# A change to a kernel

A Trainium2 kernel in raw Bass. Each change is traced through the code before it is run; then its result is given, and at the end why.

## The inputs

From the reference program:

~~~python
D_MODEL = 1024
BATCH = 1
SEQ = 256
DEPTH = 2
DN_HEADS = 8
DN_HEAD_DIM = 128
DN_WIDTH = DN_HEADS * DN_HEAD_DIM
DN_CONV = 4
DN_CHUNK = 64
SWA_Q_HEADS = 16
SWA_KV_HEADS = 2
SWA_HEAD_DIM = 64
SWA_GROUP = SWA_Q_HEADS // SWA_KV_HEADS
SWA_WIDTH = SWA_Q_HEADS * SWA_HEAD_DIM
SWA_KV_WIDTH = SWA_KV_HEADS * SWA_HEAD_DIM
WINDOW = 128
SWA_BLOCK = 128
ROPE_THETA = 500000.0
ROPE_DIM = SWA_HEAD_DIM // 4
D_FF = 2816
FFN_CONV = 3
EPS = 1e-6
IN_SIZES = (3 * DN_WIDTH, DN_WIDTH, DN_HEADS, DN_HEADS, SWA_WIDTH, SWA_KV_WIDTH, SWA_KV_WIDTH, D_MODEL, D_MODEL)
IN_TOTAL = 4 * DN_WIDTH + 2 * DN_HEADS + SWA_WIDTH + 2 * SWA_KV_WIDTH + 2 * D_MODEL
ATT_HEADS = 8
ATT_HEAD_DIM = 64
ATT_WIDTH = ATT_HEADS * ATT_HEAD_DIM
IDX_HEADS = 4
IDX_DIM = 64
TOPK_MAX = 256
Q_BLOCK = 128
M_HEADS = 4
M_HEAD_DIM = 128
M_WIDTH = M_HEADS * M_HEAD_DIM
CHUNK = 128
CONV_K = 4
ROPE_THETA_2 = 10000.0
_drawn_inputs = setup_inputs
def setup_inputs(seed=0):
    out = dict(first_inputs(seed))
    for name, value in second_inputs(seed + 1).items():
        if name != "x":
            out[name + "_2"] = value
    return out
def setup_inputs(seed=0):
    import zlib
    import numpy as np
    out = dict(_drawn_inputs(seed))
    spreads = {}
    factors = {'norm_mix': 2.865,
     'dn_norm': 3.683,
     'swa_q_norm': 8.0,
     'swa_k_norm': 8.0,
     'ffn_conv_b': 3.102,
     'ffn1_norm_2': 4.249,
     'mix_norm_2': 2.928,
     'conv_b_2': 25.696,
     'q_norm_2': 8.0,
     'k_norm_2': 8.0,
     'm_norm_2': 6.422,
     'ffn2_norm_2': 6.161}
    for name, (base, spread) in spreads.items():
        noise = np.random.default_rng([zlib.crc32(name.encode()), seed]).standard_normal(out[name].shape)
        drawn = base * np.exp(spread * noise) if base else spread * noise
        out[name] = jnp.asarray(drawn.astype(out[name].dtype))
    for name, factor in factors.items():
        out[name] = (out[name] * factor).astype(out[name].dtype)
    return out
~~~

## The kernel

This version passes the check below. Parts that the changes do not touch are left out, as marked.

~~~python
from contextlib import ExitStack
import numpy as np
import concourse.bass as bass
from concourse import mybir
F32 = mybir.dt.float32
I32 = mybir.dt.int32
ALU = mybir.AluOpType
ACT = mybir.ActivationFunctionType
AXX = mybir.AxisListType.X
P = 128
T = 256
D = 1024
KT = D // P
LAYERS = 2
DFF = 2816
FT = DFF // P
FP = FT // 2
# ... lines 18 to 21 left out
NS = 3
# ... lines 23 to 32 left out
COL_EPS, COL_QS, COL_INV, COL_HPI, COL_ONE, COL_KS = range(6)
# ... lines 34 to 74 left out
V_ROWS = (67, 96, 88, 70)
# ... lines 76 to 92 stand in the diff
        for kind, n in (("aq", 2), ("qi", 1), ("qk", 4), ("vm", 2), ("om", 2), ("out", 4)):
            out.extend((kind, l, i) for i in range(n))
        ffn("g2", "u2", "d2", l)
    return out
def build(nc, a, out):
# ... lines 98 to 103 stand in the diff
            return ctx.enter_context(nc.sbuf_tensor(name, list(shape), dt))
        bank = [ctx.enter_context(nc.psum_tensor(f"bank{i}", [P, 512], F32)) for i in range(8)]
        L, B = bank[0:2], bank[2:8]
        LV = [b[:, :].rearrange("p (m t) -> p m t", m=2) for b in L]
# ... lines 108 to 111 left out
        vcol = sb("vcol", P, 8, P)
        heads = sb("heads", P, R_ALL)
        nea = sb("nea", P, 16)
        ccol = sb("ccol", P, KT)
# ... lines 116 to 118 left out
        sinr = sb("sinr", P, T)
        lnb = sb("lnb", P, T)
# ... lines 121 to 127 stand in the diff
        kd = sb("kd", P, 2, T)
        vtok = sb("vtok", P, 2, P)
        small = sb("small", P, 512)
        def ar(at, *shape):
            n = int(np.prod(shape))
            v = arena[:, at:at + n]
            if len(shape) == 2:
                return v.rearrange("p (a b) -> p a b", a=shape[0])
            if len(shape) == 3:
                return v.rearrange("p (a b c) -> p a b c", a=shape[0], b=shape[1])
            return v
        qkv = ar(0, 24, T)
        QM, LL, LO = ar(6144, 4, 4, P), ar(8192, 4, 4, P), ar(10240, 4, 4, P)
        Y, YT, W = ar(12288, 4, 4, P), ar(14336, 4, 4, P), ar(16384, 4, 4, P)
        KX, VX, QD = ar(18432, 4, 4, P), ar(20480, 4, 4, P), ar(22528, 2, 4, P)
        U, S1, WT, oT = ar(8192, 4, 4, P), ar(14336, 2, 4, P), ar(16384, 2, 4, P), ar(10240, HD, T)
        OSQ, ORV = ar(12288, 4, 512), ar(14336, 4, 512)
        CV, EV, SV, RV = ar(12288, 2, 512), ar(13312, 2, 512), ar(14336, 2, 512), ar(15360, 2, 512)
# ... lines 146 to 152 stand in the diff
        hid = ar(0, FT, T)
        FA, FB, FC = ar(5632, 2, 512), ar(6656, 2, 512), ar(7680, 2, 512)
        mrg, yb = ar(0, KT, T), ar(2048, KT, T)
        qkm = ar(0, KT, T)
# ... lines 157 to 161 left out
        IX, IW, IM = zf[:, 0:384], zf[:, 384:768], zf[:, 768:1152]
        IT = zf[:, 1152:1920].rearrange("p (a b) -> p a b", a=2)
# ... lines 164 to 174 left out
        def col(i):
            return K[:, C_COL + i:C_COL + i + 1]
        ident, ones = k(C_IDENT), k(C_ONES)
# ... lines 178 to 184 left out
        def sem(name):
            return ctx.enter_context(nc.semaphore(name))
        inputs_landed = sem("inputs_landed")
        output_stored = sem("output_stored")
# ... lines 189 to 194 stand in the diff
        winv_done = sem("winv_done")
# ... lines 196 to 217 left out
        squares_ready = sem("squares_ready")
# ... lines 219 to 225 stand in the diff
        d_coef = sem("d_coef")
# ... lines 227 to 234 left out
        rows_max = sem("rows_max")
# ... lines 236 to 242 stand in the diff
        m_columns = sem("m_columns")
# ... lines 244 to 250 left out
        index_read = sem("index_read")
# ... lines 252 to 258 stand in the diff
        d_exp = sem("d_exp")
        w_copied = sem("w_copied")
        in_copied = sem("in_copied")
        out_factor = sem("out_factor")
        rope_factor = sem("rope_factor")
# ... lines 264 to 270 stand in the diff
        m_factor = sem("m_factor")
        head_squared = sem("head_squared")
# ... lines 273 to 277 left out
        w_landed = [ctx.enter_context(nc.semaphore(f"weights_landed{i}")) for i in range(NS)]
# ... lines 279 to 287 stand in the diff
            if kind in ("s1", "s2"):
                return in_copied, INC[key]
# ... lines 290 to 299 left out
            if kind == "out":
                return x_done, X0["out", l] + i + 1
            if kind == "ua":
# ... lines 303 to 309 stand in the diff
            if key[0] in ("s1", "s2", "swq", "z", "ga", "gb", "aq", "qi", "vm", "om"):
# ... lines 311 to 314 left out
        def slot(q):
            return ring[q % NS]
        wname = dict(ua="w_up", ul="w_up", g1="ffn1_w_gate_2", u1="ffn1_w_up_2", g2="ffn2_w_gate_2", u2="ffn2_w_up_2",
                     ud="w_down", d1="ffn1_w_down_2", d2="ffn2_w_down_2", ada="w_ada", dno="w_dn_out", swo="w_swa_out",
                     wo="w_o", out="w_out_2")
# ... lines 320 to 324 left out
        landed = {}
        total = [0] * NS
        for q, (kind, _, _) in enumerate(chunks):
# ... lines 328 to 330 left out
        def _(sp):
# ... lines 332 to 358 left out
                load(hrow[0:1, at:at + n], a[name].rearrange("(o l) n -> o (l n)", o=1))
# ... lines 360 to 366 stand in the diff
                    dst = s[:, :].rearrange("p (t n) -> p t n", t=KT)
                    for at, c0, n in (S1_COLS if kind == "s1" else S2_COLS):
                        sp.dma_start(dst[:, :, at:at + n], w[:, :, c0:c0 + n]).then_inc(w_landed[q % NS], 16)
                    continue
                if kind in ("ud", "d1", "d2"):
                    w = a[wname[kind]][l].rearrange("(t p) n -> p t n", p=P)
                    sp.dma_start(s[:, 0:2 * D].rearrange("p (t n) -> p t n", t=2), w[:, 2 * i:2 * i + 2, :]).then_inc(w_landed[q % NS], 16)
# ... lines 374 to 387 left out
        def _(pe):
            mm, tr = nc.tensor.matmul, nc.tensor.transpose
            cnt = dict(rs=0, rp=0, sc=0, pt=0, pv=0, lot=0)
            def arrive(key):
                q = Q[key]
                pe.wait_ge(w_landed[q % NS], landed[q])
                if key in R and R[key] >= 2:
                    pe.wait_ge(*release(by_turn[R[key] - 2]))
                return slot(q)[:, 0:2 * D].rearrange("p (t n) -> p t n", t=KT)
            def linear(key, rhs, norm=None):
                w = arrive(key)
                o = LV[R[key] % 2]
                for m in range(2):
                    for t in range(KT):
                        if norm is not None and m == 0:
                            pe.wait_ge(norm_ready, KT * norm + t + 1)
                        last = mm(o[:, m, :], w[:, t, m * P:(m + 1) * P], rhs[:, t, :], start=(t == 0), stop=(t == KT - 1))
# ... lines 405 to 412 stand in the diff
                for tt in range(2):
# ... lines 414 to 448 left out
            def attention(nh, qt, g_of, v_of):
# ... lines 450 to 479 left out
                for lot in range(nh // 4):
# ... lines 481 to 485 left out
                    for h4 in range(4):
                        if h4 < 3:
                            turn(cnt["lot"] % 2, h4 + 1)
# ... lines 489 to 498 stand in the diff
                    w = slot(q)[:, 0:2 * D].rearrange("p (t n) -> p t n", t=2)
                    for t in range(2):
                        for m in range(KT):
                            last = mm(B[m // 2][:, (m % 2) * T:(m % 2) * T + T], w[:, t, m * P:(m + 1) * P], hid[:, 2 * i + t, :],
                                      start=(i == 0 and t == 0 and m % 2 == 0), stop=(i == FP - 1 and t == 1),
                                      skip_group_check=True)
                    last.then_inc(chunk_multiplied, 1)
# ... lines 506 to 512 left out
            mm(B[2][:, T:2 * T], ones[0:1, :], posf[0:1, :], start=True, stop=True).then_inc(start_transposed, 1)
            for u, b in enumerate((B[3], B[4], B[5], L[0])):
                for m in range(2):
                    for tt in range(2):
                        last = tr(b[:, m * T + tt * P:m * T + (tt + 1) * P], xin[:, tt, (2 * u + m) * P:(2 * u + m + 1) * P], ident)
                last.then_inc(start_transposed, 1)
            for l in range(LAYERS):
# ... lines 520 to 544 stand in the diff
                rope([swq[:, 2 * j:2 * j + 2, :] for j in range(4)] + [kd[:, :, :]], [True] * 5, C_PERM1)
                pe.wait_ge(rope_added, cnt["rp"])
                pe.wait_ge(head_normed, 8 * l + 8)
                pe.wait_ge(silu_done, 12 * l + 12)
# ... lines 549 to 636 left out
                for i in range(4):
                    pe.wait_ge(out_squared, 4 * l + i + 1)
                    if i >= 2:
# ... lines 640 to 646 stand in the diff
                for i in range(4):
                    linear(("dno", l, i), oT)
# ... lines 649 to 656 left out
            for l in range(LAYERS):
                ni = 4 + 3 * l
# ... lines 659 to 733 left out
        def _(dve):
            v = nc.vector
            count = [0]
            def then(*ins):
                for i in ins:
                    i.then_inc(v_chain, 1)
# ... lines 740 to 757 stand in the diff
                dst = CV[:, n % 2, :].rearrange("p (m t) -> p m t", m=2)
                causal_taps(ps, dst, taps, cols, bias, conv_done)
            def causal_taps(ps, dst, taps, cols, bias, signal):
# ... lines 761 to 763 left out
                for s in range(1, taps):
                    ins = [v.scalar_tensor_tensor(out=dst[:, m, s:T], in0=ps[:, m, 0:T - s], scalar=cols(taps - 1 - s, m),
                                                  in1=dst[:, m, s:T], op0=ALU.mult, op1=ALU.add) for m in range(2)]
                    if s < taps - 1:
                        then(*ins)
# ... lines 769 to 784 stand in the diff
                    if w is None:
# ... lines 786 to 803 left out
            def attention(nh, mask, sink):
# ... lines 805 to 827 left out
                def normalised(lot):
# ... lines 829 to 837 left out
                    v.tensor_tensor(SP[:, buf, :, P:3 * P], SP[:, buf, :, P:3 * P], bcast(r[:, 1, :], 2 * P), ALU.mult).then_inc(probs_ready, 1)
                n = nh // 4
                masked(0)
                for lot in range(n):
                    if lot + 1 < n:
                        masked(lot + 1)
# ... lines 844 to 862 stand in the diff
                                               op0=ALU.mult, op1=ALU.add).then_inc(x_done, 1)
# ... lines 864 to 866 left out
            ins = []
# ... lines 868 to 881 left out
            for u, b in enumerate((B[3], B[4], B[5], L[0])):
                dve.wait_ge(start_transposed, u + 2)
                v.tensor_copy(x[:, 2 * u:2 * u + 2, :], b[:, :].rearrange("p (m t) -> p m t", m=2)).then_inc(x_done, 1)
            dve.wait_ge(start_a, 1)
            then(v.tensor_scalar_add(modc[:, 0:KT], modc[:, 0:KT], 1.0), v.tensor_scalar(nea[:, :], nea[:, :], -1.0, None, ALU.mult))
            then(v.reciprocal(modc[:, 0:KT], modc[:, 0:KT]))
            v.tensor_tensor(ccol[:, :], ccol[:, :], modc[:, 0:KT], ALU.mult).then_inc(start_v, 1)
# ... lines 889 to 921 stand in the diff
                v.scalar_tensor_tensor(out=sm(7), in0=sm(4), scalar=-1.0, in1=sm(6), op0=ALU.mult, op1=ALU.mult).then_inc(d_coef, 1)
                rope([(swq[:, 2 * j:2 * j + 2, :], vc(0, l, VA["swa_q_norm"]), 2) for j in range(4)]
                     + [(kd[:, :, :], vc(0, l, VA["swa_k_norm"]), 2)], cosr[:, :], sinr[:, :])
                dve.wait_ge(rope_added, turned[0])
                gcc, beta, nbe, kc = sm2(5, 8), sm2(4, 8), sm2(7, 8), sm(8, 8)
# ... lines 927 to 980 left out
                for i in range(4):
# ... lines 982 to 985 left out
                    ins = v.tensor_tensor(o, o, zbuf[:, 2 * i:2 * i + 2, :], ALU.mult)
                    if i < 3:
                        then(ins)
                    else:
                        ins.then_inc(out_normed, 1)
# ... lines 991 to 1056 stand in the diff
                wi = sm2(5, 4)
                for hh in range(4):
                    dve.wait_ge(index_done, 4 * l + hh + 1)
                    b = B[hh % 2]
                    dst = IX if hh == 0 else IT[:, hh % 2, :]
                    then(v.tensor_scalar(dst[:, 0:P], b[:, 0:P], 0.0, wi[:, 0, hh:hh + 1], ALU.max, ALU.mult))
                    v.tensor_scalar(dst[:, P:3 * P], b[:, P:3 * P], 0.0, wi[:, 1, hh:hh + 1], ALU.max, ALU.mult).then_inc(index_read, 1)
# ... lines 1064 to 1117 left out
                for c in range(2):
                    for j in range(4):
                        ins = v.scalar_tensor_tensor(out=atT[:, 4 + j, c * P:(c + 1) * P], in0=B[2 if c == 0 else 5][:, j * P:(j + 1) * P],
                                                     scalar=vc(3, l, 66 + j), in1=gab[:, j, c * P:(c + 1) * P], op0=ALU.mult, op1=ALU.mult)
                        if (c, j) == (1, 3):
                            ins.then_inc(m_added, 1)
                        else:
                            then(ins)
# ... lines 1126 to 1135 stand in the diff
                dve.wait_ge(final_transposed, u + 1)
                v.tensor_copy(xin2[:, u // 2, 512 * (u % 2):512 * (u % 2) + 512], B[u][:, :]).then_inc(final_copied, 1)
        @block.scalar
        def _(act):
            a_ = nc.scalar.activation
            count = [0]
            def then(*ins):
                for i in ins:
                    i.then_inc(a_chain, 1)
                count[0] += len(ins)
                act.wait_ge(a_chain, count[0])
            def rsqrt(dst, src, scale, bias, name):
# ... lines 1148 to 1164 stand in the diff
                    if yes:
# ... lines 1166 to 1170 left out
            def attention(nh, sink):
                def exps(lot):
                    gl = lots[0] + lot
                    buf = gl % 2
# ... lines 1175 to 1186 left out
                def copies():
                    for _ in range(4):
# ... lines 1189 to 1194 left out
                        if turned[0] % 2 == 0 and turned[0] >= 2:
                            pair = pairs[0]
                            act.wait_ge(head_weighed, 2 * pair + 2)
                            a_(atT[:, pair % (nh // 2), :], L[pair % 2][:, 0:T], ACT.Copy).then_inc(pair_copied, 1)
# ... lines 1199 to 1201 left out
                for lot in range(n):
                    if lot + 1 < n:
# ... lines 1204 to 1214 stand in the diff
            act.wait_ge(start_v, 3)
            then(a_(sinr[:, :], ta, ACT.Sin))
# ... lines 1217 to 1223 stand in the diff
                     a_(sm(3), sm(2), ACT.Exp))
# ... lines 1225 to 1248 stand in the diff
                for g in range(4):
# ... lines 1250 to 1258 left out
                for s in range(1, LEVELS):
                    for g in range(4):
# ... lines 1261 to 1264 left out
                        a_(W[:, g, :, :], B[g % 2][:, :].rearrange("p (a b) -> p a b", a=4), ACT.Copy).then_inc(w_copied, 1)
# ... lines 1266 to 1269 left out
                norm(2 * l + 1, 24)
                for i in range(FP):
# ... lines 1272 to 1285 stand in the diff
                a_(kd[:, :, :], LV[R["s2", l, 0] % 2], ACT.Copy).then_inc(in_copied, 1)
# ... lines 1287 to 1306 stand in the diff
                a_(mAR[:, 1, :, :], B[4][:, :].rearrange("p (a b) -> p a b", a=4), ACT.Copy).then_inc(m_arc, 1)
# ... lines 1308 to 1312 left out
                a_(sm(24, 8), sm(24, 8), ACT.Exp).then_inc(m_expd, 1)
                act.wait_ge(m_w, l + 1)
                rsqrt(sm(27, 8), sm(27, 8), 1.0 / P, 0.0, m_factor)
# ... lines 1316 to 1322 stand in the diff
            def rope_squares(pieces):
                for j, src, n in pieces:
# ... lines 1325 to 1342 stand in the diff
                    for g in range(4):
# ... lines 1344 to 1370 left out
~~~

## The check

Each version is built for the chip and then run in the instruction-level simulator with its race detector on. The run must end, and the outputs must be finite and agree with the reference within bounds. A version can fail by a data race, a semaphore race, a deadlock, NaN or inf, wrong values, a read of memory that it has not written, or a refusal by the build. The simulator fills memory that was never written with NaN and refuses most reads of bytes that still belong to an earlier tile.

## Change 1, to the kernel above

~~~diff
--- before.py
+++ after.py
@@ -76,17 +76,22 @@
 R_ALOG, R_DTB, R_SINK, R_GB, R_ALL = 0, 16, 32, 64, 80
 def schedule():
     out = []
-    def ffn(kind_a, kind_b, kind_d, l):
-        for i in range(FP):
-            out.append((kind_a, l, i))
-            out.append((kind_b, l, i))
-        out.extend((kind_d, l, i) for i in range(FP))
+    def ffn(kind_a, kind_b, kind_d, l, ada=None):
+        for i in range(FP + 1):
+            if i < FP:
+                out.append((kind_a, l, i))
+                out.append((kind_b, l, i))
+            if ada is not None:
+                out.extend(("ada", ada, 2 * i + m) for m in range(2))
+            if i >= 1:
+                out.append((kind_d, l, i - 1))
     for l in range(LAYERS):
-        out.extend(("ada", l, i) for i in range(24))
+        if l == 0:
+            out.extend(("ada", 0, i) for i in range(24))
         out.append(("s1", l, 0))
-        for kind, n in (("qkv", 12), ("swq", 4), ("z", 4), ("ga", 4), ("gb", 4), ("dno", 4), ("swo", 4), ("wo", 4)):
+        for kind, n in (("qkv", 12), ("z", 4), ("ga", 4), ("gb", 4), ("swq", 4), ("dno", 4), ("swo", 4), ("wo", 4)):
             out.extend((kind, l, i) for i in range(n))
-        ffn("ua", "ul", "ud", l)
+        ffn("ua", "ul", "ud", l, ada=l + 1 if l + 1 < LAYERS else None)
     for l in range(LAYERS):
         ffn("g1", "u1", "d1", l)
         out.append(("s2", l, 0))
@@ -98,6 +103,15 @@
     chunks = schedule()
     Q = {key: q for q, key in enumerate(chunks)}
     unbanked = ("ada", "ud", "d1", "d2")
+    M, M_OF, n_m, n_ada = {}, [], 0, 0
+    for key in chunks:
+        if key[0] == "ada":
+            n_ada += 1
+            M_OF.append((False, n_ada))
+        else:
+            M[key] = n_m
+            n_m += 1
+            M_OF.append((True, n_m))
     R = {key: r for r, key in enumerate(k for k in chunks if k[0] not in unbanked)}
     with ExitStack() as ctx:
         def sb(name, *shape, dt=F32):
@@ -121,7 +135,6 @@
         rinv = sb("rinv", P, T)
         arena = sb("arena", P, 23552)
         zbuf = sb("zbuf", P, KT, T)
-        ezb = sb("ezb", P, KT, T)
         gab = sb("gab", P, KT, T)
         gbb = sb("gbb", P, KT, T)
         swq = sb("swq", P, KT, T)
@@ -146,7 +159,9 @@
         T1, TU, TL = ar(16384, 2, 512), ar(17408, 2, 512), ar(18432, 2, 512)
         RSQ, RRV, rtmp = ar(16384, 5, 512), ar(19456, 5, 512), ar(12288, 512)
         xin2 = ar(16384, 2, D)
-        tmp = ar(0, KT, T)
+        acc = ar(12288, 6 * D)
+        HSQ = ar(6144, 8, 512)
+        tmp = ar(20480, KT, T)
         SP = ar(0, 2, 4, 384)
         PT = ar(3072, 2, 384)
         atT = ar(12288, KT, T)
@@ -189,6 +204,7 @@
         chunk_multiplied = sem("chunk_multiplied")
         start_transposed = sem("start_transposed")
         norm_sum = sem("norm_sum")
+        mod_summed = sem("mod_summed")
         head_sum_done = sem("head_sum_done")
         decay_sums = sem("decay_sums")
         prep_done = sem("prep_done")
@@ -219,7 +235,7 @@
         norm_unbiased = sem("norm_unbiased")
         norm_ready = sem("norm_ready")
         conv_done = sem("conv_done")
-        silu_done = sem("silu_done")
+        chunk_modulated = sem("chunk_modulated")
         d_x = sem("d_x")
         d_glog = sem("d_glog")
         d_gcc = sem("d_gcc")
@@ -236,7 +252,6 @@
         probs_ready = sem("probs_ready")
         merged = sem("merged")
         hidden_ready = sem("hidden_ready")
-        gate_used = sem("gate_used")
         fconv_done = sem("fconv_done")
         x_done = sem("x_done")
         m_gates = sem("m_gates")
@@ -252,7 +267,7 @@
         final_copied = sem("final_copied")
         start_a = sem("start_a")
         norm_factor = sem("norm_factor")
-        conv_exp = sem("conv_exp")
+        silu_done = sem("silu_done")
         head_factor = sem("head_factor")
         d_e = sem("d_e")
         d_egc = sem("d_egc")
@@ -264,7 +279,7 @@
         exp_done = sem("exp_done")
         probs_copied = sem("probs_copied")
         pair_copied = sem("pair_copied")
-        ffn_exp = sem("ffn_exp")
+        ffn_act = sem("ffn_act")
         m_l = sem("m_l")
         m_arc = sem("m_arc")
         m_expd = sem("m_expd")
@@ -279,9 +294,10 @@
         v_chain, a_chain = vector_order, scalar_order
         xs = [("x", 0, 4)] + [(n, l, 8) for l in range(LAYERS) for n in ("wo", "ffn")] \
             + [(n, l, 4) for l in range(LAYERS) for n in ("ffn1", "out", "ffn2")]
-        X0, total_x = {}, 0
+        X0, total_x, x_steps = {}, 0, []
         for n, l, c in xs:
             X0[n, l] = total_x
+            x_steps.append([total_x + (u + 1) * c // 4 for u in range(4)])
             total_x += c
         def release(key):
             kind, l, i = key
@@ -303,7 +319,7 @@
                 return fconv_done, FP * l + i + 1
             fi = {"ul": l, "g1": 2 + 2 * l, "u1": 2 + 2 * l, "g2": 3 + 2 * l, "u2": 3 + 2 * l}[kind]
             if kind[0] == "g":
-                return gate_used, FP * (fi - 2) + i + 1
+                return ffn_act, FP * fi + i + 1
             return hidden_ready, FP * fi + i + 1
         INC, n_inc = {}, 0
         for key in chunks:
@@ -360,7 +376,8 @@
             assert n_in[0] == N_IN, n_in
             for q, (kind, l, i) in enumerate(chunks):
                 if q >= NS:
-                    sp.wait_ge(chunk_multiplied, q - NS + 1)
+                    by_tensor, n_used = M_OF[q - NS]
+                    sp.wait_ge(chunk_multiplied if by_tensor else chunk_modulated, n_used)
                 s = slot(q)
                 if kind in ("s1", "s2"):
                     w = a["w_in" if kind == "s1" else "w_in_2"][l].rearrange("(t p) n -> p t n", p=P)
@@ -405,8 +422,8 @@
                 last.then_inc(chunk_multiplied, 1)
             def sum_squares(ni):
                 for t in range(KT):
-                    if t % 4 == 0:
-                        pe.wait_ge(squares_ready, 2 * ni + t // 4 + 1)
+                    if t % 2 == 0:
+                        pe.wait_ge(squares_ready, 4 * ni + t // 2 + 1)
                     last = mm(B[4][:, 0:T], ones, tmp[:, t, :], start=(t == 0), stop=(t == KT - 1))
                 last.then_inc(norm_sum, 1)
             def token_major(rhs_of, dst):
@@ -489,10 +506,13 @@
                         weigh(4 * lot + h4, n0 + h4)
                     cnt["lot"] += 1
             def ffn(ka, kb, kc, l, ni, fi):
-                for i in range(FP):
-                    linear((ka, l, i), h, norm=ni if i == 0 else None)
-                    linear((kb, l, i), h)
-                for i in range(FP):
+                for i in range(FP + 1):
+                    if i < FP:
+                        linear((ka, l, i), h, norm=ni if i == 0 else None)
+                        linear((kb, l, i), h)
+                    if i >= 1:
+                        down(kc, l, i - 1, fi)
+            def down(kc, l, i, fi):
                     q = Q[kc, l, i]
                     pe.wait_ge(w_landed[q % NS], landed[q])
                     pe.wait_ge(hidden_ready, FP * fi + i + 1)
@@ -520,25 +540,23 @@
                 sum_squares(2 * l)
                 if l == 0:
                     pe.wait_ge(start_v, 4)
-                for i in range(24):
-                    w = arrive(("ada", l, i))
-                    for m in range(2):
-                        for t in range(KT):
-                            last = mm(B[5][:, 2 * i + m:2 * i + m + 1], w[:, t, m * P:(m + 1) * P], ccol[:, t:t + 1],
-                                      start=(t == 0), stop=(t == KT - 1))
-                    last.then_inc(chunk_multiplied, 1)
+                pe.wait_ge(chunk_modulated, 24 * (l + 1))
+                for m in range(48):
+                    last = mm(B[5][:, m:m + 1], acc[:, m * P:(m + 1) * P], ones[:, 0:1], start=True, stop=True)
+                last.then_inc(mod_summed, 1)
                 special("s1", l, 2 * l)
                 for i in range(12):
                     linear(("qkv", l, i), h)
-                    if 3 <= i < 11:
-                        n = 8 * l + i - 3
+                for kind in ("z", "ga", "gb"):
+                    for i in range(4):
+                        linear((kind, l, i), h)
+                for i in range(4):
+                    linear(("swq", l, i), h)
+                    for n in (8 * l + 2 * i, 8 * l + 2 * i + 1):
                         pe.wait_ge(head_squared, n + 1)
                         if n >= 2:
                             pe.wait_ge(head_factor, n - 1)
-                        mm(B[(i - 3) % 2][:, :], ones, SV[:, (i - 3) % 2, :], start=True, stop=True).then_inc(head_sum_done, 1)
-                for kind in ("swq", "z", "ga", "gb"):
-                    for i in range(4):
-                        linear((kind, l, i), h)
+                        mm(B[n % 2][:, :], ones, HSQ[:, n % 8, :], start=True, stop=True).then_inc(head_sum_done, 1)
                 pe.wait_ge(d_glog, l + 1)
                 glog = sm2(0, 8)
                 mm(B[5][:, 0:16], k(C_TRIU), sm(0), start=True, stop=True).then_inc(decay_sums, 1)
@@ -640,7 +658,7 @@
                         pe.wait_ge(out_factor, 4 * l + i - 1)
                     mm(B[i % 2][:, :], ones, OSQ[:, i, :], start=True, stop=True).then_inc(osum_done, 1)
                 pe.wait_ge(out_factor, 4 * l + 4)
-                pe.wait_ge(in_copied, INC["gb", l, 3])
+                pe.wait_ge(in_copied, INC["swq", l, 3])
                 attention(16, swq, lambda hh: hh // 8, lambda hh, tt: vtok[:, tt, 64 * (hh // 8):64 * (hh // 8) + 64])
                 pe.wait_ge(out_normed, l + 1)
                 pe.wait_ge(pair_copied, cnt["pv"] // 2)
@@ -740,18 +758,26 @@
                 count[0] += len(ins)
                 dve.wait_ge(v_chain, count[0])
             B5v = B[5][:, :].rearrange("p (c n) -> p c n", c=2)
-            def square(ni, x_count):
-                dve.wait_ge(x_done, x_count)
-                for s in range(2):
-                    xx = x[:, 4 * s:4 * s + 4, :]
-                    v.tensor_tensor(tmp[:, 4 * s:4 * s + 4, :], xx, xx, ALU.mult).then_inc(squares_ready, 1)
+            def modulate(l, i):
+                q = Q["ada", l, i]
+                dve.wait_ge(w_landed[q % NS], landed[q])
+                w = slot(q)[:, 0:2 * D].rearrange("p (t n) -> p t n", t=KT)
+                dst = acc[:, 256 * i:256 * i + 256]
+                then(v.tensor_scalar(dst, w[:, 0, :], ccol[:, 0:1], None, ALU.mult))
+                for t in range(1, KT):
+                    ins = v.scalar_tensor_tensor(out=dst, in0=w[:, t, :], scalar=ccol[:, t:t + 1], in1=dst, op0=ALU.mult, op1=ALU.add)
+                    if t < KT - 1:
+                        then(ins)
+                    else:
+                        ins.then_inc(chunk_modulated, 1)
             def scale(ni, cols, biased):
+                dve.wait_ge(x_done, x_steps[ni][3])
                 dve.wait_ge(norm_factor, ni + 1)
                 for t in range(KT):
                     v.scalar_tensor_tensor(out=(tmp if biased else h)[:, t, :], in0=x[:, t, :], scalar=cols(t), in1=rinv[:, :],
                                                op0=ALU.mult, op1=ALU.mult).then_inc(norm_unbiased if biased else norm_ready, 1)
             def conv(key, n, taps, cols, bias):
-                dve.wait_ge(chunk_multiplied, Q[key] + 1)
+                dve.wait_ge(chunk_multiplied, M[key] + 1)
                 if n >= 2:
                     dve.wait_ge(silu_done, n - 1)
                 ps = LV[R[key] % 2]
@@ -769,16 +795,6 @@
                     else:
                         then(ins[0])
                         ins[1].then_inc(signal, 1)
-            def silu(n, dst):
-                dve.wait_ge(conv_exp, n + 1)
-                e = EV[:, n % 2, :]
-                then(v.tensor_scalar_add(e, e, 1.0))
-                then(v.reciprocal(e, e))
-                v.tensor_tensor(dst, CV[:, n % 2, :].rearrange("p (m t) -> p m t", m=2), e.rearrange("p (m t) -> p m t", m=2),
-                                    ALU.mult).then_inc(silu_done, 1)
-            def sigmoid(buf):
-                then(v.tensor_scalar_add(buf, buf, 1.0))
-                then(v.reciprocal(buf, buf))
             turned, factored, normed_n = [0], [0], [0]
             def rope(pieces, cos, sin):
                 for j, (src, w, tiles) in enumerate(pieces):
@@ -844,19 +860,13 @@
                     normalised(lot)
                 lots[0] += n
             def hidden(key, fi, i, act):
-                dve.wait_ge(chunk_multiplied, Q[key] + 1)
+                dve.wait_ge(chunk_multiplied, M[key] + 1)
                 v.tensor_tensor(hid[:, 2 * i:2 * i + 2, :], act.rearrange("p (m t) -> p m t", m=2), LV[R[key] % 2], ALU.mult).then_inc(hidden_ready, 1)
             def gated_ffn(ka, kb, kc, l, fi, name):
                 for i in range(FP):
-                    dve.wait_ge(ffn_exp, FP * fi + i + 1)
-                    if i >= 2:
-                        dve.wait_ge(hidden_ready, FP * fi + i - 1)
-                    fa = FA[:, i % 2, :]
-                    sigmoid(fa)
-                    v.tensor_tensor(FB[:, i % 2, :], fa, L[R[ka, l, i] % 2][:, :], ALU.mult).then_inc(gate_used, 1)
-                    dve.wait_ge(gate_used, FP * (fi - 2) + i + 1)
-                    hidden((kb, l, i), fi, i, FB[:, i % 2, :])
-                dve.wait_ge(chunk_multiplied, Q[kc, l, FP - 1] + 1)
+                    dve.wait_ge(ffn_act, FP * fi + i + 1)
+                    hidden((kb, l, i), fi, i, FA[:, i % 2, :])
+                dve.wait_ge(chunk_multiplied, M[kc, l, FP - 1] + 1)
                 for m in range(4):
                     xx = x[:, 2 * m:2 * m + 2, :]
                     v.scalar_tensor_tensor(out=xx, in0=B[m][:, :].rearrange("p (m t) -> p m t", m=2), scalar=0.5, in1=xx,
@@ -889,33 +899,25 @@
             dve.wait_ge(start_v, 4)
             for l in range(LAYERS):
                 va = VT[0, l]
-                square(2 * l, X0["wo", l])
-                dve.wait_ge(chunk_multiplied, Q["ada", l, 23] + 1)
+                if l == 0:
+                    for i in range(24):
+                        modulate(0, i)
+                dve.wait_ge(mod_summed, l + 1)
                 then(v.tensor_tensor(modc[:, :], B[5][:, 0:48], vcol[:, va, 0:48], ALU.add))
                 then(v.scalar_tensor_tensor(out=scol[:, 0:8], in0=modc[:, 8:16], scalar=1.0, in1=vcol[:, va, 48:56], op0=ALU.add, op1=ALU.mult),
                      v.scalar_tensor_tensor(out=scol[:, 8:16], in0=modc[:, 32:40], scalar=1.0, in1=vcol[:, va, 56:64], op0=ALU.add, op1=ALU.mult))
                 scale(2 * l, lambda t: scol[:, t:t + 1], True)
-                dve.wait_ge(chunk_multiplied, Q["s1", l, 0] + 1)
+                dve.wait_ge(chunk_multiplied, M["s1", l, 0] + 1)
                 then(v.tensor_tensor(sm2(1, 8), B5v[:, :, 128:136], over(heads[:, R_DTB + 8 * l:R_DTB + 8 * l + 8], 2), ALU.add))
                 v.scalar_tensor_tensor(out=sm(2), in0=sm(1), scalar=-1.0, in1=sm(1), op0=ALU.mult, op1=ALU.min).then_inc(d_x, 1)
                 vb = VT[1, l]
-                for i in range(13):
-                    if i < 12:
-                        conv(("qkv", l, i), 12 * l + i, 4, lambda tap, m: vcol[:, vb, 24 * tap + 2 * i + m:24 * tap + 2 * i + m + 1], None)
-                    if i >= 1:
-                        silu(12 * l + i - 1, qkv[:, 2 * i - 2:2 * i, :])
+                for i in range(12):
+                    conv(("qkv", l, i), 12 * l + i, 4, lambda tap, m: vcol[:, vb, 24 * tap + 2 * i + m:24 * tap + 2 * i + m + 1], None)
                 dve.wait_ge(d_e, l + 1)
                 then(v.scalar_tensor_tensor(out=sm(3), in0=sm(1), scalar=0.0, in1=sm(3), op0=ALU.max, op1=ALU.add),
                      v.tensor_scalar_add(sm(4), sm(4), 1.0))
                 v.tensor_tensor(sm2(0, 8), sm2(3, 8), over(nea[:, 8 * l:8 * l + 8], 2), ALU.mult).then_inc(d_glog, 1)
                 then(v.reciprocal(sm(4), sm(4)))
-                dve.wait_ge(in_copied, INC["z", l, 3])
-                sigmoid(ezb[:, :, :])
-                then(v.tensor_tensor(zbuf[:, :, :], zbuf[:, :, :], ezb[:, :, :], ALU.mult))
-                dve.wait_ge(in_copied, INC["ga", l, 3])
-                sigmoid(gab[:, :, :])
-                dve.wait_ge(in_copied, INC["gb", l, 3])
-                sigmoid(gbb[:, :, :])
                 dve.wait_ge(decay_sums, l + 1)
                 v.tensor_copy(sm(5), B[5][:, 0:16]).then_inc(d_gcc, 1)
                 dve.wait_ge(d_egc, l + 1)
@@ -991,66 +993,65 @@
                 attention(16, K[:, C_SWA:C_SWA + 384], heads[:, R_SINK + 16 * l:R_SINK + 16 * l + 16])
                 for i in range(4):
                     key = ("dno", l, i)
-                    dve.wait_ge(chunk_multiplied, Q[key] + 1)
+                    dve.wait_ge(chunk_multiplied, M[key] + 1)
                     v.tensor_tensor(mrg[:, 2 * i:2 * i + 2, :], LV[R[key] % 2], gab[:, 2 * i:2 * i + 2, :], ALU.mult).then_inc(merged, 1)
                 for i in range(4):
                     key = ("swo", l, i)
-                    dve.wait_ge(chunk_multiplied, Q[key] + 1)
+                    dve.wait_ge(chunk_multiplied, M[key] + 1)
                     y2 = yb[:, 2 * i:2 * i + 2, :]
                     then(v.tensor_tensor(y2, LV[R[key] % 2], gbb[:, 2 * i:2 * i + 2, :], ALU.mult))
                     v.tensor_tensor(mrg[:, 2 * i:2 * i + 2, :], mrg[:, 2 * i:2 * i + 2, :], y2, ALU.add).then_inc(merged, 1)
                 for i in range(4):
                     key = ("wo", l, i)
-                    dve.wait_ge(chunk_multiplied, Q[key] + 1)
+                    dve.wait_ge(chunk_multiplied, M[key] + 1)
                     for m in range(2):
                         t = 2 * i + m
                         v.scalar_tensor_tensor(out=x[:, t, :], in0=LV[R[key] % 2][:, m, :], scalar=modc[:, 16 + t:17 + t],
                                                    in1=x[:, t, :], op0=ALU.mult, op1=ALU.add).then_inc(x_done, 1)
-                square(2 * l + 1, X0["ffn", l])
                 scale(2 * l + 1, lambda t: scol[:, 8 + t:9 + t], True)
                 vf = VT[2, l]
-                for i in range(FP):
-                    dve.wait_ge(chunk_multiplied, Q["ua", l, i] + 1)
+                for i in range(FP + 1):
+                    if l == 0:
+                        for m in range(2):
+                            if i >= 1:
+                                modulate(1, 2 * i - 2 + m)
+                    if i == FP:
+                        break
+                    dve.wait_ge(chunk_multiplied, M["ua", l, i] + 1)
                     if i >= 2:
                         dve.wait_ge(hidden_ready, FP * l + i - 1)
-                    fa, fb, fc = FA[:, i % 2, :], FB[:, i % 2, :], FC[:, i % 2, :]
+                    fa, fb = FA[:, i % 2, :], FB[:, i % 2, :]
                     causal_taps(LV[R["ua", l, i] % 2], fb.rearrange("p (m t) -> p m t", m=2), 3,
                                 lambda tap, m: vcol[:, vf, FT * tap + 2 * i + m:FT * tap + 2 * i + m + 1],
                                 lambda m: vcol[:, vf, 66 + 2 * i + m:67 + 2 * i + m], fconv_done)
-                    dve.wait_ge(ffn_exp, FP * l + i + 1)
-                    sigmoid(fa)
-                    then(v.tensor_tensor(fc, fa, fb, ALU.mult))
-                    hidden(("ul", l, i), l, i, fc)
-                dve.wait_ge(chunk_multiplied, Q["ud", l, FP - 1] + 1)
+                    dve.wait_ge(ffn_act, FP * l + i + 1)
+                    hidden(("ul", l, i), l, i, fa)
+                if l == 0:
+                    for m in range(2):
+                        modulate(1, 2 * FP + m)
+                dve.wait_ge(chunk_multiplied, M["ud", l, FP - 1] + 1)
                 for t in range(KT):
                     v.scalar_tensor_tensor(out=x[:, t, :], in0=B[t // 2][:, (t % 2) * T:(t % 2) * T + T], scalar=modc[:, 40 + t:41 + t],
                                                in1=x[:, t, :], op0=ALU.mult, op1=ALU.add).then_inc(x_done, 1)
             for l in range(LAYERS):
                 ni, vd = 4 + 3 * l, VT[3, l]
-                square(ni, X0["ffn1", l])
                 scale(ni, lambda t: vcol[:, vd, t:t + 1], False)
                 gated_ffn("g1", "u1", "d1", l, 2 + 2 * l, "ffn1")
-                square(ni + 1, X0["out", l])
                 scale(ni + 1, lambda t: vcol[:, vd, 8 + t:9 + t], False)
-                dve.wait_ge(chunk_multiplied, Q["s2", l, 0] + 1)
+                dve.wait_ge(chunk_multiplied, M["s2", l, 0] + 1)
                 gb0 = heads[:, R_GB + 8 * l:R_GB + 8 * l + 8]
                 then(v.tensor_tensor(sm2(1, 4), B5v[:, :, 68:72], over(gb0[:, 0:4], 2), ALU.add),
                      v.tensor_tensor(sm2(2, 4), B5v[:, :, 72:76], over(gb0[:, 4:8], 2), ALU.add),
                      v.tensor_copy(sm2(5, 4), B5v[:, :, 64:68]),
                      v.memset(vaug[:, :, :, 128:129], 1.0))
                 v.scalar_tensor_tensor(out=sm(3, 8), in0=sm(2, 8), scalar=-1.0, in1=sm(2, 8), op0=ALU.mult, op1=ALU.min).then_inc(m_pre, 1)
-                for i in range(5):
-                    n = 24 + 4 * l + i
-                    if i < 4:
-                        conv(("qk", l, i), n, 4, lambda tap, m: vcol[:, vd, 24 + 8 * tap + 2 * i + m:25 + 8 * tap + 2 * i + m],
-                             lambda m: vcol[:, vd, 56 + 2 * i + m:57 + 2 * i + m])
-                    if i >= 1:
-                        silu(n - 1, qkm[:, 2 * i - 2:2 * i, :])
+                for i in range(4):
+                    conv(("qk", l, i), 24 + 4 * l + i, 4, lambda tap, m: vcol[:, vd, 24 + 8 * tap + 2 * i + m:25 + 8 * tap + 2 * i + m],
+                         lambda m: vcol[:, vd, 56 + 2 * i + m:57 + 2 * i + m])
                 dve.wait_ge(m_l, l + 1)
                 then(v.tensor_scalar(sm(6, 8), sm(2, 8), -1.0, 0.0, ALU.mult, ALU.max))
                 v.tensor_tensor(sm(0, 8), sm(6, 8), sm(4, 8), ALU.add).then_inc(m_gates, 1)
                 dve.wait_ge(in_copied, INC["om", l, 1])
-                sigmoid(gab[:, 0:4, :])
                 dve.wait_ge(silu_done, 24 + 4 * l + 4)
                 rope([(swq[:, 0:2, :], vc(3, l, 64), 2), (swq[:, 2:4, :], vc(3, l, 64), 2), (swq[:, 4:6, :], None, 0),
                       (kd[:, :, :], vc(3, l, 65), 1)], K[:, C_COS2:C_COS2 + T], K[:, C_SIN2:C_SIN2 + T])
@@ -1126,10 +1127,9 @@
                 attention(8, IM, None)
                 for i in range(4):
                     key = ("out", l, i)
-                    dve.wait_ge(chunk_multiplied, Q[key] + 1)
+                    dve.wait_ge(chunk_multiplied, M[key] + 1)
                     xx = x[:, 2 * i:2 * i + 2, :]
                     v.tensor_tensor(xx, xx, LV[R[key] % 2], ALU.add).then_inc(x_done, 1)
-                square(ni + 2, X0["ffn2", l])
                 scale(ni + 2, lambda t: vcol[:, vd, 16 + t:17 + t], False)
                 gated_ffn("g2", "u2", "d2", l, 3 + 2 * l, "ffn2")
             for u in range(4):
@@ -1148,17 +1148,19 @@
                 then(a_(dst, src, ACT.Ln, bias=col(COL_EPS), scale=scale))
                 a_(dst, dst, ACT.Exp, bias=bias, scale=-0.5).then_inc(name, 1)
             def norm(ni, shift):
+                nc.scalar.preload_act_table_set("natural_log_exp_and_others")
+                for u in range(4):
+                    act.wait_ge(x_done, x_steps[ni][u])
+                    a_(tmp[:, 2 * u:2 * u + 2, :], x[:, 2 * u:2 * u + 2, :], ACT.Square).then_inc(squares_ready, 1)
                 act.wait_ge(norm_sum, ni + 1)
                 rsqrt(rinv[:, :], B[4][:, 0:T], 1.0 / D, 0.0, norm_factor)
                 if shift is not None:
                     for t in range(KT):
                         act.wait_ge(norm_unbiased, KT * ni + t + 1)
                         a_(h[:, t, :], tmp[:, t, :], ACT.Identity, bias=modc[:, shift + t:shift + t + 1], scale=1.0).then_inc(norm_ready, 1)
-            def exp_of_conv(n):
+            def silu_of_conv(n, dst):
                 act.wait_ge(conv_done, n + 1)
-                if n >= 2:
-                    act.wait_ge(silu_done, n - 1)
-                a_(EV[:, n % 2, :], CV[:, n % 2, :], ACT.Exp, scale=-1.0).then_inc(conv_exp, 1)
+                a_(dst, CV[:, n % 2, :].rearrange("p (m t) -> p m t", m=2), ACT.Silu).then_inc(silu_done, 1)
             sums = [0]
             def rope(normed):
                 for j, yes in enumerate(normed):
@@ -1204,11 +1206,11 @@
                         exps(lot + 1)
                     copies()
                 lots[0] += n
-            def exps_of(key, fi, i):
-                act.wait_ge(chunk_multiplied, Q[key] + 1)
+            def silu_of_gate(key, fi, i):
+                act.wait_ge(chunk_multiplied, M[key] + 1)
                 if i >= 2:
                     act.wait_ge(hidden_ready, FP * fi + i - 1)
-                a_(FA[:, i % 2, :], L[R[key] % 2][:, :], ACT.Exp, scale=-1.0).then_inc(ffn_exp, 1)
+                a_(FA[:, i % 2, :], L[R[key] % 2][:, :], ACT.Silu).then_inc(ffn_act, 1)
             act.wait_ge(start_v, 2)
             then(a_(modc[:, 0:KT], ccol[:, :], ACT.Exp, scale=-1.0))
             a_(nea[:, :], heads[:, R_ALOG:R_ALOG + 16], ACT.Exp).then_inc(start_a, 1)
@@ -1217,7 +1219,7 @@
             a_(cosr[:, :], tc_, ACT.Sin, bias=col(COL_HPI), scale=-1.0).then_inc(start_a, 1)
             for l in range(LAYERS):
                 norm(2 * l, 0)
-                act.wait_ge(chunk_multiplied, Q["s1", l, 0] + 1)
+                act.wait_ge(chunk_multiplied, M["s1", l, 0] + 1)
                 act.wait_ge(d_x, l + 1)
                 then(a_(vtok[:, :, :], B[5][:, :].rearrange("p (c n) -> p c n", c=2)[:, :, 0:P], ACT.Copy),
                      a_(sm2(4, 8), B[5][:, :].rearrange("p (c n) -> p c n", c=2)[:, :, 136:144], ACT.Exp, scale=-1.0),
@@ -1225,24 +1227,20 @@
                 a_(kd[:, :, :], LV[R["s1", l, 0] % 2], ACT.Copy).then_inc(in_copied, 1)
                 a_(sm(3), sm(3), ACT.Ln, bias=col(COL_ONE), scale=1.0).then_inc(d_e, 1)
                 for i in range(12):
-                    exp_of_conv(12 * l + i)
-                    if 3 <= i < 11:
-                        n = 8 * l + i - 3
+                    silu_of_conv(12 * l + i, qkv[:, 2 * i:2 * i + 2, :])
+                for kind, buf, func in (("z", zbuf, ACT.Silu), ("ga", gab, ACT.Sigmoid), ("gb", gbb, ACT.Sigmoid)):
+                    for i in range(4):
+                        act.wait_ge(chunk_multiplied, M[kind, l, i] + 1)
+                        a_(buf[:, 2 * i:2 * i + 2, :], LV[R[kind, l, i] % 2], func).then_inc(in_copied, 1)
+                nc.scalar.preload_act_table_set("natural_log_exp_and_others")
+                for i in range(4):
+                    act.wait_ge(chunk_multiplied, M["swq", l, i] + 1)
+                    a_(swq[:, 2 * i:2 * i + 2, :], LV[R["swq", l, i] % 2], ACT.Copy).then_inc(in_copied, 1)
+                    for n in (8 * l + 2 * i, 8 * l + 2 * i + 1):
                         act.wait_ge(head_sum_done, n + 1)
                         if n >= 2:
                             act.wait_ge(head_normed, n - 1)
-                        rsqrt(RV[:, n % 2, :], B[n % 2][:, :], 1.0, col(COL_QS) if i - 3 < 4 else 0.0, head_factor)
-                for i in range(4):
-                    act.wait_ge(chunk_multiplied, Q["swq", l, i] + 1)
-                    a_(swq[:, 2 * i:2 * i + 2, :], LV[R["swq", l, i] % 2], ACT.Copy).then_inc(in_copied, 1)
-                for i in range(4):
-                    act.wait_ge(chunk_multiplied, Q["z", l, i] + 1)
-                    then(a_(zbuf[:, 2 * i:2 * i + 2, :], LV[R["z", l, i] % 2], ACT.Copy))
-                    a_(ezb[:, 2 * i:2 * i + 2, :], LV[R["z", l, i] % 2], ACT.Exp, scale=-1.0).then_inc(in_copied, 1)
-                for kind, buf in (("ga", gab), ("gb", gbb)):
-                    for i in range(4):
-                        act.wait_ge(chunk_multiplied, Q[kind, l, i] + 1)
-                        a_(buf[:, 2 * i:2 * i + 2, :], LV[R[kind, l, i] % 2], ACT.Exp, scale=-1.0).then_inc(in_copied, 1)
+                        rsqrt(RV[:, n % 2, :], B[n % 2][:, :], 1.0, col(COL_QS) if n % 8 < 4 else 0.0, head_factor)
                 act.wait_ge(d_gcc, l + 1)
                 a_(sm(6), sm(5), ACT.Exp).then_inc(d_egc, 1)
                 rope([True] * 5)
@@ -1272,14 +1270,14 @@
                     act.wait_ge(fconv_done, FP * l + i + 1)
                     if i >= 2:
                         act.wait_ge(hidden_ready, FP * l + i - 1)
-                    a_(FA[:, i % 2, :], FB[:, i % 2, :], ACT.Exp, scale=-1.0).then_inc(ffn_exp, 1)
+                    a_(FA[:, i % 2, :], FB[:, i % 2, :], ACT.Silu).then_inc(ffn_act, 1)
             for l in range(LAYERS):
                 ni = 4 + 3 * l
                 norm(ni, None)
                 for i in range(FP):
-                    exps_of(("g1", l, i), 2 + 2 * l, i)
+                    silu_of_gate(("g1", l, i), 2 + 2 * l, i)
                 norm(ni + 1, None)
-                act.wait_ge(chunk_multiplied, Q["s2", l, 0] + 1)
+                act.wait_ge(chunk_multiplied, M["s2", l, 0] + 1)
                 act.wait_ge(m_pre, l + 1)
                 then(a_(vtok[:, :, 0:64], B[5][:, :].rearrange("p (c n) -> p c n", c=2)[:, :, 0:64], ACT.Copy),
                      a_(sm(4, 8), sm(3, 8), ACT.Exp))
@@ -1287,20 +1285,21 @@
                 a_(sm(4, 8), sm(4, 8), ACT.Ln, bias=col(COL_ONE), scale=1.0).then_inc(m_l, 1)
                 for kind, n, t0 in (("aq", 2, 0), ("qi", 1, 4)):
                     for i in range(n):
-                        act.wait_ge(chunk_multiplied, Q[kind, l, i] + 1)
+                        act.wait_ge(chunk_multiplied, M[kind, l, i] + 1)
                         a_(swq[:, t0 + 2 * i:t0 + 2 * i + 2, :], LV[R[kind, l, i] % 2], ACT.Copy).then_inc(in_copied, 1)
                 for i in range(4):
-                    exp_of_conv(24 + 4 * l + i)
+                    silu_of_conv(24 + 4 * l + i, qkm[:, 2 * i:2 * i + 2, :])
                 for i in range(2):
                     key = ("vm", l, i)
-                    act.wait_ge(chunk_multiplied, Q[key] + 1)
+                    act.wait_ge(chunk_multiplied, M[key] + 1)
                     src = LV[R[key] % 2].rearrange("p c (h e) -> p c h e", h=2)
                     then(a_(vaug[:, 0, 2 * i:2 * i + 2, 0:P], src[:, 0], ACT.Copy))
                     a_(vaug[:, 1, 2 * i:2 * i + 2, 0:P], src[:, 1], ACT.Copy).then_inc(in_copied, 1)
                 for i in range(2):
                     key = ("om", l, i)
-                    act.wait_ge(chunk_multiplied, Q[key] + 1)
-                    a_(gab[:, 2 * i:2 * i + 2, :], LV[R[key] % 2], ACT.Exp, scale=-1.0).then_inc(in_copied, 1)
+                    act.wait_ge(chunk_multiplied, M[key] + 1)
+                    a_(gab[:, 2 * i:2 * i + 2, :], LV[R[key] % 2], ACT.Sigmoid).then_inc(in_copied, 1)
+                nc.scalar.preload_act_table_set("natural_log_exp_and_others")
                 rope([True, True, False, True])
                 act.wait_ge(m_rows, l + 1)
                 then(a_(mAR[:, 0, :, :], B[3][:, :].rearrange("p (a b) -> p a b", a=4), ACT.Copy))
@@ -1316,7 +1315,7 @@
                 attention(8, False)
                 norm(ni + 2, None)
                 for i in range(FP):
-                    exps_of(("g2", l, i), 3 + 2 * l, i)
+                    silu_of_gate(("g2", l, i), 3 + 2 * l, i)
         @block.gpsimd
         def _(pool):
             g_ = nc.gpsimd
@@ -1325,18 +1324,16 @@
                     pool.wait_ge(in_copied, n)
                     g_.tensor_tensor(RSQ[:, j, :].rearrange("p (m t) -> p m t", m=2), src, src, ALU.mult).then_inc(rope_squared, 1)
             for l in range(LAYERS):
-                for i in range(11):
+                for i in range(16):
                     if i < 8:
                         n = 8 * l + i
                         pool.wait_ge(silu_done, 12 * l + i + 1)
-                        if n >= 2:
-                            pool.wait_ge(head_sum_done, n - 1)
                         qq = qkv[:, 2 * i:2 * i + 2, :]
-                        g_.tensor_tensor(SV[:, n % 2, :].rearrange("p (m t) -> p m t", m=2), qq, qq, ALU.mult).then_inc(head_squared, 1)
-                    if i >= 3:
-                        n = 8 * l + i - 3
+                        g_.tensor_tensor(HSQ[:, i, :].rearrange("p (m t) -> p m t", m=2), qq, qq, ALU.mult).then_inc(head_squared, 1)
+                    else:
+                        n = 8 * l + i - 8
                         pool.wait_ge(head_factor, n + 1)
-                        qq = qkv[:, 2 * i - 6:2 * i - 4, :]
+                        qq = qkv[:, 2 * i - 16:2 * i - 14, :]
                         g_.tensor_tensor(qq, qq, RV[:, n % 2, :].rearrange("p (m t) -> p m t", m=2), ALU.mult).then_inc(head_normed, 1)
                 rope_squares([(j, swq[:, 2 * j:2 * j + 2, :], INC["swq", l, j]) for j in range(4)] + [(4, kd[:, :, :], INC["s1", l, 0])])
                 for s in range(LEVELS):
~~~

### Trace

1. The diff in order.
- `schedule()`: down chunks interleave with gate/up chunks. Layer 1's `ada` chunks move into layer 0's FFN, and `z, ga, gb` come before `swq`.
- `M`/`M_OF` split chunk counts between TensorE and VectorE.
- `ezb` is removed. New arena views are `acc` (12288..18432) and `HSQ` (6144..10240); `tmp` moves to 20480..22528.
- Semaphores: `mod_summed`, `chunk_modulated`, `ffn_act` in; `gate_used`, `conv_exp`, `ffn_exp` out. `silu_done` is now raised by ScalarE.
- `x_steps` is added; `release` for gates uses `ffn_act`; the SP wait is chosen by `M_OF`.
- `sum_squares` waits per two tiles. `down` is interleaved and accumulates in B[0..3]. Modulation becomes 48 one-column matmuls into B[5]. Head sums move to the `swq` loop.
- VectorE: `square`, `silu`, `sigmoid` removed; `modulate` added; `scale` waits on `x_done`.
- ScalarE: `norm` squares in four steps; Silu and Sigmoid are written directly; table preloads are added.
- GpSimd: 16 trips, with squares into `HSQ`.

2. Does the 3-slot ring deadlock in layer 0's FFN? The order is ua0 ul0 ada0 ada1 ua1 ul1 ada2 ada3 ud0 ua2. The load of ul1 waits for ada0, ada2 for ada1, ada3 for ua1, ud0 for ul1, and ua2 for ada2. VectorE runs conv0, hidden0, mod0, mod1, conv1, hidden1, mod2, mod3, conv2. TensorE's ul1 needs `hidden_ready` 1, which hidden0 gives before any modulation. In the middle, ada4's load waits for ud0, which needs only `hidden_ready` 1. At the end, i=11 gives mod20 and mod21, then `2 * FP + m` gives 22 and 23, matching ada22, ada23, ud10. No cycle appears.

3. Are the slot counts right? `M_OF` holds `(True, n_m)` after the increment, so it equals M+1, the count after that chunk's multiply. An `ada` entry gives the count raised by the last tap of `modulate`. Layer 0 reaches 24 and layer 1 reaches 48, matching `24 * (l + 1)`. Each reload waits for the exact reader of its slot.

4. Is the modulation value the same? `acc[p, n]` sums w[p,t,n]·c[p,t] over eight t, each step chained by `then`. `mm(B[5][:, m:m + 1], acc[:, m * P:...], ones[:, 0:1])` sums over p. Chunk i covers columns 256i..256i+255, so m = 2i and 2i+1, as before. Each start clears bits, not data, per the Trainium skill's PSUM page, and the other columns are already final. The value holds.

5. Does `acc` collide? `CV`, `RV` and `atT` share 12288 onward. Layer 1's modulation follows `scale(1)`, which waits for every `wo` step of x; TensorE had by then passed `swo`, the reader of `atT`. Layer 1's conv follows `mod_summed`. FFN buffers end at 8704. These uses are ordered.

6. Does `down` interleaving break accumulation? Its groups sit in B[0..3], while the linears write L[0..1]. Start is set only for i=0, t=0, m even, so the odd half finds clear bits and overwrites. The readers of B[0..3] at the end wait for the last down. It closes.

7. Gate buffers: ScalarE writes `FA[i % 2]` after `hidden_ready` FP·fi+i-1, the reader of i-2. For fi=2, i=0, `ffn_act` reaches 23, equal to `FP * fi + i + 1`. The L bank is released by that same activation.

8. Head sums: `HSQ` has eight distinct slots, so its writers need no reuse wait inside a layer. TensorE n waits `head_squared` n+1 and `head_factor` n-1 before B[n%2]. ScalarE waits `head_normed` n-1 before RV is reused. At n=0, 7 and 15 the counts meet. Layer 1's first write follows `silu_done` 13, after layer 0's FFN.

9. Removed waits on `in_copied` for z, ga and gb: the copies now precede `swq` on ScalarE, and attention on TensorE waits for `INC["swq", l, 3]`. The readers of gab and gbb come after `dno` and `swo`, so they are covered.

10. `x_steps`: ni=0 gives [1,2,3,4]; ni=1 (`wo`, base 4, c=8) gives [6,8,10,12], each covering two tiles. For ni=4, layer 1's `ffn` is entry 4 of `xs`. The steps match x's tiles.

11. Do those finer steps still protect the bank the sums are written to? `sum_squares` writes `B[4][:, 0:T]`. At the start, `for u, b in enumerate((B[3], B[4], B[5], L[0]))` has VectorE copy each bank into x and raise `x_done`. So `x_done` is 1 after B[3] is read, and 2 only after B[4] is read. The removed `square(0, X0["wo", 0])` waited for 4 before any `squares_ready`.

12. The new chain for u=0: ScalarE does `act.wait_ge(x_done, x_steps[ni][u])` with value 1, squares tiles 0 and 1, and raises `squares_ready` to 1. TensorE at t=0 waits for `4 * 0 + 0 + 1` = 1 and issues `mm(B[4][:, 0:T], ones, tmp[:, 0, :], start=True...)`. The t=1 matmul has no wait. Only t=2 waits for 2, which implies the B[4] copy. The first two matmuls therefore have no edge from VectorE's read of B[4] at u=1.

13. Does another wait close it? `sum_squares(2 * l)` directly follows the start transposes; `pe.wait_ge(start_v, 4)` comes after it. ScalarE's waits before `norm(0, 0)` in the printed lines are `start_v` 2 and 3. VectorE's only `start_v` increment after the copies is on `ccol`, directly before `dve.wait_ge(start_v, 4)`, so it is the fourth; the third precedes the copies. The left-out ScalarE start lines are one or two and show no `x_done` wait. TensorE has itself finished the B[4] transposes, but that says nothing of VectorE's read.

14. Consequence: a TensorE write and a VectorE read share bank B[4] in all four quadrants, unordered. The Trainium skill's PSUM page says such a pair at once raises a collision and must be guarded by bank and quadrant. Later norms do not repeat this: their x steps read L or B[0..3], never B[4].

15. Weighing: ring, counts and buffer reuse close. The start-up overlap on B[4] has no ordering on any schedule, even if timing often puts the copy first, and it comes before everything else in layer 0. The forecast is a race reported on PSUM bank B[4] between the first norm sum and the second start copy. The remaining doubt is whether left-out start lines add an order.

Verdict before the run: it fails with a data race (chance of passing: 14 in 100).

### Result

The version failed with a data race.

~~~text
PsumBankConflict: PSUM bank conflict (core 0): PE WRITE(bank6) and the earlier DVE READ(bank6) both use PSUM bank 6, partitions 0-31, and nothing orders them: the earlier instruction is DVE instruction #20 and engine PE is only synchronized with DVE instructions through #19.
Prior Instruction I-8957 : DVE TensorCopy wait:S[start_transposed]>=3 out=[dt.float32@x_set+512:[[2048, 128], [1, 512]]] in=[dt.float32@bank6_set:[[512, 128], [1, 512]]]  update:S[x_done]++1
Current Instruction I-864 :  PE Matmult wait:S[squares_ready]>=1 out=[dt.float32@bank6_set:[[512, 128], [1, 256]]] in=[dt.float32@arena_set+20480:[[23552, 128], [1, 256]], dt.float32@constants_set+128:[[3208, 128], [1, 128]]] start_tensor_calc=True stop_tensor_calc=False tile_size=(128, 128) tile_position=(0, 0) 
~~~

## Trying a fix

Step 12 found it: the DVE TensorCopy waiting `start_transposed`>=3 is the u=1 read of bank6, `B[4]`; the PE Matmult waiting `squares_ready`>=1 is the t=0 sum. PE knows DVE only through #19. PE needs `x_done` 2 there, once, leaving the finer square steps untouched.

~~~diff
--- before.py
+++ after.py
@@ -538,4 +538,6 @@
                 last.then_inc(start_transposed, 1)
             for l in range(LAYERS):
+                if l == 0:
+                    pe.wait_ge(x_done, 2)
                 sum_squares(2 * l)
                 if l == 0:
~~~

`x_done` 2 is raised by the u=1 copy itself, so both early matmuls follow its read. The copies depend only on transposes that TensorE issued earlier, so no wait cycle arises, and VectorE alone raises `x_done` in order. No count changes. Later norms write `B[4]` after its readers, which precede their x steps. The remaining risk is a second fault in arena reuse around left-out lines, hidden by this early stop. Chance of passing: 82 in 100.

The patched version passed the check.

The run confirms that PE's first norm sum is now ordered behind the second start copy; the patched version was not run on a chip. This cures the fault without excess order: it gives up only the overlap of the first two matmuls with that copy. The check reported no second fault behind it. The forecast's "depend only on transposes that TensorE issued earlier" also rests on left-out VectorE start lines, which precede the copies.

## Why change 1 failed

The deciding rule is the Trainium skill's PSUM page: a TensorE write and a VectorE read of one bank and quadrant must be kept apart by a semaphore. Before the change, `square(0, X0["wo", 0])` supplied that order by waiting for all four start copies. The matmul also overwrites columns that may not have been copied yet, so on a chip `x` could be spoiled as well when the timing overlaps.

The trace in hindsight. Steps 11 and 12 decided it, and the message bears them out, as it does step 13's conclusion that no other wait closes the gap.
Step 2, "needs only `hidden_ready` 1": `down` also waits for `w_landed[q % NS]`, and ul1 precedes it on the queue.
Step 4, "each step chained by `then`": the t=7 one instead raises `chunk_modulated`.
Step 13, "The left-out ScalarE start lines are one or two": none are. The hunk ends at the `nea` activation, the two printed lines follow, and the next hunk opens with `cosr`. Step 15's doubt about left-out start lines therefore had no ScalarE basis.
Step 13's "the third precedes the copies" rested on left-out VectorE lines. The patched version's pass supports the simulator side of the ring, count and buffer steps.

To carry over. When a wait for all pieces of a tensor is split into per-piece waits, check whether the old wait also guarded memory, such as a PSUM bank, that an engine downstream of the wait rewrites, and trace what the first, smallest count still orders.
